# A change to a kernel

A Trainium2 kernel in raw Bass. Each change is traced through the code before it is run; then its result is given, and at the end why.

## The inputs

From the reference program:

~~~python
D_MODEL = 1024
BATCH = 1
SEQ = 512
DEPTH = 2
CHUNK = 64
HGRN_BLOCK = 16
SB_BLOCK = 128
N_EVEN = (DEPTH + 1) // 2
N_ODD = DEPTH // 2
A_HEADS = 4
A_DK = 128
A_DV = 128
A_QK = A_HEADS * A_DK
A_V = A_HEADS * A_DV
B_HEADS = 4
B_HD = 128
B_WIDTH = B_HEADS * B_HD
P_EVEN = 2 * A_QK + 2 * A_V + 3 * B_WIDTH
MIX_EVEN = A_V + B_WIDTH
C_HEADS = 8
C_DQK = 64
C_DV = 128
C_QK = C_HEADS * C_DQK
C_V = C_HEADS * C_DV
C_CONV = 4
P_ODD = 2 * C_QK + 2 * C_V + 2 * C_HEADS
FFN_DIM = 2816
FFN_CONV = 3
EPS = 1e-6
DEPTH_2 = 1
HEAD_DIM = 64
N_HEADS = D_MODEL // HEAD_DIM
N_HEADS_A = N_HEADS // 2
N_HEADS_B = N_HEADS - N_HEADS_A
DILATED_CONFIGS = ((128, 1), (512, 4), (2048, 16))
BLOCK = 128
KV_RANK = D_MODEL // 8
IDX_HEADS = 8
IDX_DIM = 64
IDX_SCALE = (IDX_HEADS * IDX_DIM) ** -0.5
TOPK_MAX = 256
D_FF = -(-8 * D_MODEL // (3 * 256)) * 256
D_IN = sum(SPLITS)
_drawn_inputs = setup_inputs
def setup_inputs(seed=0):
    out = dict(first_inputs(seed))
    for name, value in second_inputs(seed + 1).items():
        if name != "x":
            out[name + "_2"] = value
    return out
def setup_inputs(seed=0):
    import zlib
    import numpy as np
    out = dict(_drawn_inputs(seed))
    spreads = {}
    factors = {'norm_mix_g': 4.187,
     'norm_ffn_g': 4.337,
     'hgrn_norm_g': 7.382,
     'odd_conv_b': 7.48,
     'odd_norm_g': 8.0,
     'ffn_conv_b': 5.152,
     'b_ada_2': 3.361,
     'g_attn_2': 3.771,
     'kv_norm_g_2': 8.0,
     'g_ffn_2': 8.0,
     'g_final_2': 2.791}
    for name, (base, spread) in spreads.items():
        noise = np.random.default_rng([zlib.crc32(name.encode()), seed]).standard_normal(out[name].shape)
        drawn = base * np.exp(spread * noise) if base else spread * noise
        out[name] = jnp.asarray(drawn.astype(out[name].dtype))
    for name, factor in factors.items():
        out[name] = (out[name] * factor).astype(out[name].dtype)
    return out
~~~

## The kernel

This version passes the check below. Parts that the changes do not touch are left out, as marked.

~~~python
from contextlib import ExitStack
import numpy as np
import concourse.bass as bass
from concourse import mybir
F32 = mybir.dt.float32
F32R = mybir.dt.float32r
U8 = mybir.dt.uint8
ALU = mybir.AluOpType
ACT = mybir.ActivationFunctionType
ds = bass.ds
P = 128
D = 1024
T = 512
KT = D // P
NTB = T // P
# ... lines 16 to 18 left out
CHUNK = 1024
RAW = 2
SPL = 4
TRI = sum(T - P * i for i in range(NTB))
# ... lines 23 to 26 left out
COLS = [("ada_b", 144), ("norm_mix_g", 16), ("norm_ffn_g", 16), ("hgrn_g", 4),
        ("oconv_w", 32), ("oconv_b", 8), ("onorm_g", 8), ("fconv_w", 132), ("fconv_b", 44),
        ("final_g", 8), ("g_attn", 8), ("kv_g", 1), ("g_ffn", 8), ("g_final", 8), ("eps", 1), ("gate_b", 2)]
COL = {}
NCOL = 0
for _name, _n in COLS:
    COL[_name] = NCOL
    NCOL += _n
# ... lines 35 to 41 stand in the diff
_g = (1, 1, 1, 1)
for _name, _n, _u in PHASES:
    N0[_name], G0[_name] = NCHUNK, _g
    NCHUNK += _n
    _g = tuple(a + b for a, b in zip(_g, _u))
ADA_EARLY = 16
ADA_SLOTS = 4
# ... lines 49 to 51 left out
OFF_J = [896, 1024, 512, 0]
BANK_I = [(0, 0), (1, 0), (2, 0), (1, 384)]
BANK_J = [(1, 384), (2, 0), (1, 0), (0, 0)]
def slopes():
    s = 2.0 ** (-8.0 * (np.arange(N_HEADS, dtype=np.float32) + 1.0) / N_HEADS)
# ... lines 57 to 60 left out
PIECES = [((0, 0, 0),), ((0, 1, 0), (0, 3, 384)), ((1, 0, 0),), ((1, 1, 0), (1, 3, 384)), ((0, 2, 0), (1, 2, 256))]
# ... lines 62 to 64 left out
EARLY_HEADS = 6
EARLY_ROUNDS = 6
CONST = [("ident", 128), ("ones", 128), ("neg_incl", 128), ("neg_ones", 128), ("after", 128),
# ... lines 68 to 74 left out
def constants():
    p = np.arange(128)[:, None]
    f = np.arange(128)[None, :]
    c = np.zeros((128, NCONST), np.float32)
    c[:, CST["ident"]:][:, :128] = (p == f)
    c[:, CST["ones"]:][:, :128] = 1.0
    c[:, CST["neg_incl"]:][:, :128] = -(p >= f).astype(np.float32)
# ... lines 82 to 114 left out
def build(nc, x_in, wstream, adastream, c_in, cols_in, const_in, mask_in, gatew_in, wiw_in, wuk_in, wuv_in, out):
    with ExitStack() as ctx:
        def sem(name):
            return ctx.enter_context(nc.semaphore(name))
        def sb(name, shape, dt=F32, where=ctx):
            return where.enter_context(nc.sbuf_tensor(name, shape, dt))
        X = sb("x_res", [P, KT, T])
        raw = sb("w_raw", [P, RAW, CHUNK])
        whi = [sb(f"w_hi{s}", [P, CHUNK], F32R) for s in range(SPL)]
        wlo = [sb(f"w_lo{s}", [P, CHUNK], F32R) for s in range(SPL)]
# ... lines 125 to 138 left out
        G = [ctx.enter_context(nc.psum_tensor(f"gemm{i}", [P, T], F32)) for i in range(4)]
# ... lines 140 to 142 left out
        def const(name, n=128, rows=P):
            return cst[0:rows, CST[name]:CST[name] + n]
        def col(name, i=0, n=1):
            return cols[:, ds(COL[name] + i, n)]
        with ExitStack() as r:
            Hhi = sb("h_hi", [P, KT, T], F32R, r)
            Hlo = sb("h_lo", [P, KT, T], F32R, r)
# ... lines 150 to 177 left out
        with ExitStack() as r:
# ... lines 179 to 199 left out
            with ExitStack() as gates:
                GMR = sb("o_gm_hilo", [PAIR, T], F32R, gates)
                GIR = sb("o_gi_hilo", [PAIR, T], F32R, gates)
        with ExitStack() as r:
            sb("b_over_h", [P, 2 * KT * T], F32, r)
            T2 = sb("b_t2", [P, 18, T], F32, r)
            VA = sb("b_va", [P, NTB, T], F32, r)
# ... lines 207 to 210 left out
            Z = [zmem[:, TRI * i:TRI * i + TRI] for i in range(3)] + [cact[:].rearrange("p m n -> p (m n)")[:, 0:TRI]]
            PS = sb("b_pt", [P, 2, TRI], F32, r)
# ... lines 213 to 239 left out
        w_split = sem("w_split")
        pe_done = sem("pe_done")
        gfree = [sem(f"gemm_free{i}") for i in range(4)]
# ... lines 243 to 251 left out
        hhi_ready = sem("h_hi_tiles")
        h_ready = sem("h_tiles")
# ... lines 254 to 260 left out
        S = {}
        def sig(name):
            if name not in S:
                S[name] = sem(name)
            return S[name]
# ... lines 266 to 271 left out
        def _(sp):
# ... lines 273 to 277 left out
            def weights(n, slot, wait):
                if wait:
                    sp.wait_ge(w_split, n - RAW + 1)
# ... lines 281 to 310 left out
            sp.wait_ge(h_ready, KT * 5)
            ahead(34, 45, 25)
            first = 4 * 45 + 2 * RAW
# ... lines 314 to 323 left out
        def _(pool):
            def split_at(n, it, u, wait):
                s = u % SPL
                pool.wait_ge(raw_loaded[u % RAW], 16 * (4 // RAW) * it + 16 * (u // RAW) + 16)
                if wait:
                    pool.wait_ge(pe_done, n - SPL + 1)
                    pool.tensor_tensor(pgate[:], pgate[:], pgate[:], ALU.mult)
                pool.tensor_scalar(whi[s][:], raw[:, u % RAW, :], 1.0, 0.0, ALU.mult, ALU.add).then_inc(w_hi_done, 1)
                pool.wait_ge(w_hi_done, n + 1)
                pool.tensor_tensor(wlo[s][:], raw[:, u % RAW, :], whi[s][:].bitcast(F32), ALU.subtract).then_inc(w_split, 1)
# ... lines 334 to 343 left out
        def _(pe):
            def three(out_ap, w_h, w_l, r_h, r_l, first, last):
                pe.matmul(out_ap, w_h, r_h, start=first, stop=False)
                pe.matmul(out_ap, w_h, r_l, start=False, stop=False)
                return pe.matmul(out_ap, w_l, r_h, start=False, stop=last)
            def tile_chunk(n, s, bank, uses):
                pe.wait_ge(w_split, n + 1)
                pe.wait_ge(gfree[bank], uses)
                for k in range(KT):
                    mm = three(G[bank][:], whi[s][:, k * P:(k + 1) * P], wlo[s][:, k * P:(k + 1) * P],
                               Hhi[:, k, :], Hlo[:, k, :], k == 0, k == KT - 1)
                mm.then_inc(pe_done, 1)
            def token_body(n, s0, uses, between=None):
                for u in range(4):
                    if u and between is not None:
                        between(u)
                    s = (s0 + u) % SPL
                    pe.wait_ge(w_split, n + u + 1)
                    for j in range(NTB):
                        if u == 0:
                            pe.wait_ge(gfree[j], uses[j])
                        for kk in range(2):
                            k = 2 * u + kk
                            a, b = Hhi[:, k, j * P:(j + 1) * P], Hlo[:, k, j * P:(j + 1) * P]
                            wh, wl = whi[s][:, kk * T:(kk + 1) * T], wlo[s][:, kk * T:(kk + 1) * T]
                            pe.matmul(G[j][:], a, wh, start=(k == 0), stop=False)
                            pe.matmul(G[j][:], a, wl, start=False, stop=False)
                            mm = pe.matmul(G[j][:], b, wh, start=False, stop=(k == KT - 1))
                    mm.then_inc(pe_done, 1)
            def first_tiles(phase, fill, count=2, before={}):
                for u in range(count):
                    pe.wait_ge(gfree[u], G0[phase][u])
                for k in range(KT):
                    if k in before:
                        before[k]()
                    pe.wait_ge(h_ready, KT * fill + k + 1)
                    for u in range(count):
                        if k == 0 and u % 2 == 0:
                            pe.wait_ge(w_split, N0[phase] + u + 2)
# ... lines 383 to 385 left out
                        if k == KT - 1:
                            mm.then_inc(pe_done, 1)
            def tiles(phase, bodies, done=0, wide=2):
                if done == 0 and phase in FILL:
# ... lines 390 to 392 left out
                    first = 1
                else:
                    first = 0
# ... lines 396 to 399 left out
            def down(phase, p_fill):
                with pe.Fori(0, 2) as i:
                    c = 0
                    for m in range(4):
                        k = 0
                        pe.wait_ge(gfree[m], i + G0[phase][m])
                        for nk in DOWN:
                            pe.wait_ge(w_split, 12 * i + N0[phase] + c + 1)
# ... lines 408 to 414 left out
                            mm.then_inc(pe_done, 1)
# ... lines 416 to 442 left out
            def bcast(ps, count, c0=0):
                pe.wait_ge(rstd_ready, count)
# ... lines 445 to 463 left out
            def stick_z(h):
                if h == 0:
                    for u in (2, 3):
                        pe.wait_ge(gfree[u], G0["even_out"][u])
# ... lines 468 to 472 left out
                for u in range(2):
                    pe.wait_ge(gfree[u], G0["even_in"][u] + (6 + h if h < 2 else 9))
# ... lines 475 to 479 left out
                if h == 2:
                    pe.wait_ge(sig("stick_evict"), 1)
                    pe.wait_ge(gfree[1], G0["even_in"][1] + 9)
# ... lines 483 to 609 left out
            pe.wait_ge(h_ready, KT * FILL["even_out"] + 7)
# ... lines 611 to 627 left out
            def output_gate(c):
                n = N0["odd_in"] + 16 + c
                pe.wait_ge(w_split, n + 1)
# ... lines 631 to 635 left out
                mm.then_inc(pe_done, 1)
# ... lines 637 to 640 left out
            def mscores(h):
                rows = slice(64 * (h % 2), 64 * (h % 2) + 64)
                if h == 0:
                    for u in range(4):
                        pe.wait_ge(gfree[u], G0["odd_out"][u])
# ... lines 646 to 685 left out
            def minv_spread(h):
# ... lines 687 to 694 left out
                src = GMR if h < EARLY_HEADS else GIR
                pe.matmul(M[1 + 2 * (h % 2)][:], SELR[:, h * P:(h + 1) * P], src[:], start=True, stop=True).then_inc(sig("minv_bc"), 1)
# ... lines 697 to 716 left out
            for c in range(2, 6):
                tile_chunk(N0["idx_in"] + c, (N0["idx_in"] + c) % SPL, c % 4, G0["idx_in"][c % 4] + c // 4)
            pe.wait_ge(sig("wi_split"), 1)
            for k in range(KT):
                w = slice(8 * k, 8 * k + 8)
                mm = three(M[0][0:8, :], wi_hi[:, w], wi_lo[:, w], Hhi[:, k, :], Hlo[:, k, :], k == 0, k == KT - 1)
            mm.then_inc(sig("wi_mm"), 1)
            def index_logits(h):
                rows = slice(64 * (h % 2), 64 * (h % 2) + 64)
                bk = M if h % 2 else G
                if h == 0:
                    for u in range(4):
                        pe.wait_ge(gfree[u], G0["attn_in"][u])
# ... lines 730 to 734 left out
                for j in range(NTB):
                    b, o = BANK_J[j]
                    mm = pe.matmul(bk[b][:, o:o + P * (j + 1)], T2[rows, h // 2, j * P:(j + 1) * P], T2[rows, 4, 0:P * (j + 1)],
# ... lines 738 to 741 left out
            for j in range(NTB):
                mm = pe.transpose(M[3][:, 8 * j:8 * j + 8], wirow[:, j * P:(j + 1) * P], const("ident")[0:8, 0:8])
            mm.then_inc(sig("wi_t"), 1)
            for h in range(1, 8):
                index_logits(h)
            pe.wait_ge(sig("ckv_sq"), 1)
            pe.wait_ge(sig("ix_relu"), 8)
# ... lines 749 to 775 stand in the diff
                    rows = slice(64 * a, 64 * a + 64)
                    b, o = PAIR_J[a][j]
                    if (a, j) == (1, 1):
                        pe.wait_ge(sig("att_half"), p + 1)
                    mm = pe.matmul(SB5[b][:, o:o + P * (j + 1)], T2[rows, q0 + p % 4, j * P:(j + 1) * P],
                                   T2[rows, k0 + p % 4, 0:P * (j + 1)], start=True, stop=True)
                    if (a, j) == (0, 1):
# ... lines 783 to 805 stand in the diff
                v = VA if p < 4 else VB
                for i in range(NTB):
                    for a in range(2):
                        h = 2 * (p % 4) + a
                        mm = pe.matmul(G[2][64 * a:64 * a + 64, i * P:T], v[:, i, 64 * h:64 * h + 64],
                                       PS[:, a, OFF_I[i]:OFF_I[i] + T - P * i], start=(i == 0), stop=(i == NTB - 1))
# ... lines 812 to 827 stand in the diff
            tiles("ffn2", 11)
            down("down2", 2)
            norm(6)
        @block.vector
        def _(dve):
            link = Link(dve, dve_step)
            diags = [0]
# ... lines 835 to 837 left out
            def ada_chunks(q, turn, us, c):
                if us[0] == 0:
                    dve.wait_ge(mod_added, q - 3)
                for u in us:
                    dve.wait_ge(ada_loaded[u], 16 * turn + 16)
# ... lines 843 to 847 left out
            def residual(n, m, bank, gate):
                dve.wait_ge(pe_done, n + 1)
                dve.scalar_tensor_tensor(out=X[:, ds(m, 1), :].rearrange("p a t -> p (a t)"), in0=G[bank][:], scalar=modv[:, ds(gate + m, 1)],
                                         in1=X[:, ds(m, 1), :].rearrange("p a t -> p (a t)"), op0=ALU.mult, op1=ALU.add).then_inc(gfree[bank], 1)
            def add_square(r, m, slot, first):
                dve.wait_ge(sq_ready, m + KT * r + 1)
                if first:
# ... lines 855 to 859 left out
            def inverse_rms(n, src):
                dve.wait_ge(rms_ready, src)
# ... lines 862 to 869 left out
            def norm(r, fill, g, shift_scale, first_gain=None):
# ... lines 871 to 891 left out
                def low(k):
                    dve.wait_ge(hhi_ready, KT * fill + k + 1)
                    b = shift_scale[0] + k
                    dve.scalar_tensor_tensor(out=Hlo[:, k, :], in0=work[:, k % 4, :], scalar=modv[:, b:b + 1],
                                             in1=Hhi[:, k, :].bitcast(F32), op0=ALU.add, op1=ALU.subtract).then_inc(h_ready, 1)
# ... lines 897 to 902 left out
            for bank in range(4):
                dve.memset(rms[:, bank:bank + 1], 0.0).then_inc(gfree[bank], 1)
# ... lines 905 to 913 left out
            def first_low(k):
                dve.wait_ge(hhi_ready, k + 1)
                dve.tensor_tensor(Hlo[:, k, :], work[:, k % 4, :], Hhi[:, k, :].bitcast(F32), ALU.subtract).then_inc(h_ready, 1)
# ... lines 917 to 952 left out
                    ins = dve.tensor_tensor(PP[h % 2][:, o], PP[h % 2][:, o], const("after"), ALU.mult)
# ... lines 954 to 1025 left out
            def stick_low(k, src):
                dve.wait_ge(hhi_ready, KT * 1 + k + 1)
                dve.tensor_tensor(Hlo[:, k, :], src, Hhi[:, k, :].bitcast(F32), ALU.subtract).then_inc(h_ready, 1)
# ... lines 1029 to 1044 left out
            def split_out(h):
                dve.wait_ge(hhi_ready, KT * 4 + h + 1)
                dve.tensor_tensor(Hlo[:, h, :], work[:, h % 4, :], Hhi[:, h, :].bitcast(F32), ALU.subtract).then_inc(h_ready, 1)
# ... lines 1048 to 1070 left out
            def ffn(phase, f, conv, group=None, turn=0, c=None, groups=11):
                def bodies(begin, end, ada):
                    with dve.Fori(begin, end) as i:
                        for jj in range(2):
# ... lines 1075 to 1077 left out
                            if conv is not None:
# ... lines 1079 to 1082 left out
                                dve.scalar_tensor_tensor(out=y[:, 2:T], in0=G[2 * jj][:, 0:T - 2], scalar=cols[:, ds(2 * i + conv + jj, 1)],
                                                         in1=y[:, 2:T], op0=ALU.mult, op1=ALU.add).then_inc(gfree[2 * jj], 1)
                            dve.wait_ge(z_ready, 2 * i + FT * f + jj + 1)
                            dve.wait_ge(pe_done, 4 * i + N0[phase] + 2 * jj + 2)
                            dve.tensor_tensor(work[:, 2 + jj, :], y, G[2 * jj + 1][:], ALU.mult).then_inc(gfree[2 * jj + 1], 1)
                            dve.wait_ge(phi_ready, 2 * i + FT * f + jj + 1)
                            dve.tensor_tensor(Plo[:, ds(2 * i + jj, 1), :].rearrange("p a t -> p (a t)"), work[:, 2 + jj, :],
                                              Phi[:, ds(2 * i + jj, 1), :].rearrange("p a t -> p (a t)").bitcast(F32),
                                              ALU.subtract).then_inc(p_ready, 1)
# ... lines 1092 to 1119 left out
            dve.tensor_tensor(gw_lo[:], gw_f[:], gw_hi[:].bitcast(F32), ALU.subtract).then_inc(sig("gw_split"), 1)
            dve.tensor_copy(SELR[:], SEL).then_inc(sig("sel_ready"), 1)
            with dve.Fori(0, 2) as i:
                link.inside(i, 8)
                for u in range(4):
                    y = QK[:, ds(4 * i + u, 1), :].rearrange("p a t -> p (a t)")
                    dve.wait_ge(sig("oy"), 4 * i + u + 1)
                    for tap in range(3):
# ... lines 1128 to 1132 left out
                        else:
                            ins.then_inc(gfree[u], 1)
# ... lines 1135 to 1141 left out
            dve.tensor_tensor(GA[:], GI[:], GB[:], ALU.subtract).then_inc(sig("gate_scans"), 1)
# ... lines 1143 to 1189 left out
            def variances(turn, heads):
                dve.wait_ge(sig("mabs"), turn)
# ... lines 1192 to 1195 left out
            def inverses(turn, pair):
                dve.wait_ge(sig("mrms"), turn)
                link(dve.reciprocal(GM[:], GA[:]))
                pair_rows(pair, GM[:]).then_inc(sig("minv"), 1)
            def normed_head(h):
                dve.wait_ge(sig("minv_bc"), h + 1)
                dve.wait_ge(sig("my"), h + 1)
                if h >= 4:
                    dve.wait_ge(h_ready, KT * 4 + h - 3)
# ... lines 1205 to 1240 left out
            dve.tensor_tensor(wi_lo[:], wi_f[:], wi_hi[:].bitcast(F32), ALU.subtract).then_inc(sig("wi_split"), 1)
# ... lines 1242 to 1276 left out
            link(dve.tensor_tensor(T2[:, 5, :], T2[:, 5, :], rstdps[:], ALU.mult))
            dve.tensor_scalar(T2[:, 5, :], T2[:, 5, :], col("kv_g"), None, ALU.mult).then_inc(sig("ckv_n"), 1)
# ... lines 1279 to 1292 left out
            def logits(g):
# ... lines 1294 to 1296 left out
                if g >= 4:
                    dve.wait_ge(sig("att_t"), 5 * (g // 2 - 2) + 5)
                for j in range(NTB):
                    b, o = PAIR_J[g % 2][j]
                    bi = BI[:, g % 4, 384 - P * j:T] if g < 8 else BI[:, g % 4, seg(j)]
                    ins = dve.tensor_tensor_reduce(Z[g % 4][:, seg(j)], SB5[b][:, o:o + P * (j + 1)], bi, 1.0, TAKEN, ALU.add, ALU.max,
# ... lines 1303 to 1305 left out
                dve.tensor_scalar(nmx[:, q:q + 4], mx[:, q:q + 4], -1.0, None, ALU.mult).then_inc(sig("att_m"), 1)
            def normalise(g):
                dve.wait_ge(sig("att_e"), g + 1)
                q = 4 * (g % 4)
                link(dve.reciprocal(rsm[:, q:q + 4], sm[:, q:q + 4]))
                for j in range(NTB):
                    ins = dve.tensor_scalar(Z[g % 4][:, seg(j)], Z[g % 4][:, seg(j)], rsm[:, q + j:q + j + 1], None, ALU.mult)
# ... lines 1313 to 1319 stand in the diff
            logits(1)
            normalise(0)
            normalise(1)
            logits(2)
            logits(3)
            for p in range(8):
# ... lines 1326 to 1332 stand in the diff
                        normalise(2 * p + 2 + a)
                    if p + 2 < 8:
                        logits(2 * p + 4 + a)
            pair_low(7)
            clear_squares()
            residual_tiles("attn_out", 5, 112)
            norm(6, 8, col("g_ffn", 0, 8), (120, 128))
            ffn("ffn2", 2, None)
# ... lines 1341 to 1343 left out
        def _(act):
# ... lines 1345 to 1356 left out
            def high_tiles(shift):
                for k in range(KT):
                    act.wait_ge(t_ready, scaled[0] + k + 1)
                    act.activation(Hhi[:, k, :], work[:, k % 4, :], ACT.Identity, bias=modv[:, shift + k:shift + k + 1]).then_inc(hhi_ready, 1)
# ... lines 1361 to 1381 left out
            for k in range(KT):
                act.wait_ge(sig("first_gain"), k + 1)
                act.wait_ge(sig("first_scaled"), k + 1)
                if k >= 4:
                    act.wait_ge(h_ready, k - 3)
                link(act.activation(work[:, k % 4, :], XN[:, k, :], ACT.Identity, scale=acol[:, k:k + 1], bias=modv[:, k:k + 1]))
                act.activation(Hhi[:, k, :], work[:, k % 4, :], ACT.Copy).then_inc(hhi_ready, 1)
            act.wait_ge(c_loaded[1], 16)
            act.activation(cact[:, 1, :], cact[:, 1, :], ACT.Silu).then_inc(cact_ready, 1)
            def empty(c, tile, scale=1.0):
                act.wait_ge(pe_done, N0["even_in"] + c + 1)
                act.activation(PT[:, tile, :], G[c % 4][:], ACT.Copy, scale=scale).then_inc(gfree[c % 4], 1)
            for c in range(8):
                empty(c, 8 + c)
            for u in range(4):
                act.wait_ge(gfree[u], G0["even_in"][u] + 2)
# ... lines 1398 to 1400 left out
            act.activation(rms[:, 30:31], cols[:, 0:1], ACT.Copy).then_inc(sig("lvl_qk"), 1)
            act.activation(KP, KK[:], ACT.Copy).then_inc(sig("kp_init"), 1)
            def tokens(i, c):
                act.wait_ge(pe_done, N0["even_in"] + c)
                for j in range(4):
                    act.activation(VT[:, i, j, :], G[j][:], ACT.Copy).then_inc(gfree[j], 1)
            def head_tile(c):
                act.wait_ge(pe_done, N0["even_in"] + 20 + c + 1)
                act.activation(PT[:, c // 2 + 4 * (c % 2), :], G[c % 2][:], ACT.Copy, scale=1.0 if c % 2 else float(P) ** -0.5).then_inc(gfree[c % 2], 1)
            def stick_soft(h):
# ... lines 1411 to 1413 left out
                for b in (2, 0, 1):
                    part, bank = stick_parts(h)[b]
# ... lines 1416 to 1428 left out
            def between_blocks(L):
# ... lines 1430 to 1432 left out
                for h in range(4):
                    act.wait_ge(sig("lvl_mm"), (18 if L == 8 else 22) + h + 1)
                    if L == 8:
                        act.activation(AO8[:, h, :], M[h][:, 0:256], ACT.Copy).then_inc(sig("lvl_copied"), 1)
                    else:
                        act.activation(AO9[:, h, :], M[h][:], ACT.Copy).then_inc(sig("lvl_copied"), 1)
            def scan_copy(h):
# ... lines 1440 to 1443 left out
                act.activation(PT[:, 8 + h, :], M[h % 3][:], ACT.Copy).then_inc(sig("hgrn_copied"), 1)
# ... lines 1445 to 1447 left out
            for u in range(4):
                act.wait_ge(gfree[u], G0["even_in"][u] + 4)
# ... lines 1450 to 1470 left out
            act.activation(PT[:, 0, :], SETS[0][0][:], ACT.Copy).then_inc(sig("stick_evict"), 1)
# ... lines 1472 to 1474 left out
            def stick_high(k, src):
                act.activation(Hhi[:, k, :], src, ACT.Copy).then_inc(hhi_ready, 1)
# ... lines 1477 to 1494 left out
            def squares(r, phase, gain=None):
                act.preload_act_table(ACT.Sqrt)
                with act.Fori(0, 2) as i:
                    for u in range(4):
                        act.wait_ge(gfree[u], i + G0[phase][u] + 1)
# ... lines 1500 to 1507 left out
            def ffn(phase, f, taps, bias):
                with act.Fori(0, 11) as i:
                    for jj in range(2):
                        y = work[:, jj, :]
                        j = 2 * i + jj
                        act.wait_ge(pe_done, 4 * i + N0[phase] + 2 * jj + 1)
                        act.wait_ge(gfree[2 * jj + 1], i + G0[phase][2 * jj + 1])
                        if taps is not None:
                            act.activation(y, G[2 * jj][:], ACT.Identity, bias=cols[:, ds(j + bias, 1)],
                                           scale=cols[:, ds(j + taps + 2 * FT, 1)]).then_inc(y_ready, 1)
                            act.wait_ge(gfree[2 * jj], i + G0[phase][2 * jj] + 1)
                            act.activation(y, y, ACT.Gelu_apprx_tanh).then_inc(z_ready, 1)
                        else:
                            act.activation(y, G[2 * jj][:], ACT.Silu).then_inc(z_ready, 1)
                            act.wait_ge(z_ready, j + FT * f + 1)
                            act.activation(rms[:, 30 + jj:31 + jj], y[:, 0:1], ACT.Copy).then_inc(gfree[2 * jj], 1)
                        act.wait_ge(gfree[2 * jj + 1], i + G0[phase][2 * jj + 1] + 1)
                        act.activation(Phi[:, ds(j, 1), :].rearrange("p a t -> p (a t)"), work[:, 2 + jj, :], ACT.Copy).then_inc(phi_ready, 1)
            ffn("ffn0", 0, COL["fconv_w"], COL["fconv_b"])
            squares(2, "down0")
            act.wait_ge(pe_done, N0["odd_in"])
# ... lines 1529 to 1532 left out
            with act.Fori(0, 2) as i:
                for u in range(4):
                    c = 4 * i + u
                    y = QK[:, ds(c, 1), :].rearrange("p a t -> p (a t)")
                    act.wait_ge(pe_done, c + N0["odd_in"] + 1)
                    act.activation(y, G[u][:], ACT.Identity, bias=cols[:, ds(c + COL["oconv_b"], 1)],
                                   scale=cols[:, ds(c + COL["oconv_w"] + 24, 1)]).then_inc(sig("oy"), 1)
            for u in range(4):
                act.wait_ge(gfree[u], G0["odd_in"][u] + 2)
# ... lines 1542 to 1545 left out
            act.activation(GF[:], M[2][32:40, :], ACT.Copy).then_inc(sig("gate_copied"), 1)
# ... lines 1547 to 1553 left out
            with act.Fori(0, 2) as i:
                act.wait_ge(pe_done, 4 * i + N0["odd_in"] + 12)
                for j in range(4):
                    act.activation(OV[:, j, ds(512 * i, 512)], G[j][:], ACT.Copy).then_inc(gfree[j], 1)
# ... lines 1558 to 1560 left out
            def numerators(h):
# ... lines 1562 to 1564 left out
                act.activation(sqt[:, h % 2, :], G[3][:], ACT.Square).then_inc(sig("msq"), 1)
                act.activation(NUM[:, h, :], G[3][:], ACT.Copy).then_inc(sig("mnum"), 1)
            def gate_out(c):
                act.wait_ge(pe_done, N0["odd_in"] + 16 + c + 1)
# ... lines 1569 to 1572 left out
            def roots(turn):
                act.wait_ge(sig("mvar"), turn)
                act.activation(GA[:], GB[:], ACT.Sqrt, scale=1.0 / P).then_inc(sig("mrms"), 1)
            def head_high(h):
                act.wait_ge(sig("mixo"), h + 1)
                act.activation(Hhi[:, h, :], work[:, h % 4, :], ACT.Copy).then_inc(hhi_ready, 1)
# ... lines 1579 to 1598 left out
            act.wait_ge(pe_done, N0["idx_in"])
# ... lines 1600 to 1611 left out
            for c in range(6):
                act.wait_ge(pe_done, N0["idx_in"] + c + 1)
                if c == 5:
                    link(act.activation(sqt[:, 0, :], G[1][:], ACT.Square))
                act.activation(T2[:, c, :], G[c % 4][:], ACT.Copy).then_inc(gfree[c % 4], 1)
            act.activation(rms[:, 30:31], cols[:, 0:1], ACT.Copy).then_inc(sig("ckv_sq"), 1)
            act.wait_ge(sig("wi_mm"), 1)
            act.activation(wirow, M[0][0:8, :], ACT.Copy, scale=IDX_SCALE).then_inc(sig("wi_rows"), 1)
            act.wait_ge(sig("wi_t"), 1)
            act.activation(wi[:], M[3][:, 0:32], ACT.Copy).then_inc(sig("wi_ready"), 1)
            for h in range(8):
                bk = M if h % 2 else G
                act.wait_ge(sig("ix_mm"), h + 1)
                if h >= 2:
                    act.wait_ge(sig("ix_add"), h - 1)
                act.activation(Z[h % 2][:, 0:512], bk[0][:], ACT.Relu)
                act.activation(Z[h % 2][:, 512:1024], bk[1][:], ACT.Relu)
                act.activation(Z[h % 2][:, 1024:TRI], bk[2][:, 0:256], ACT.Relu).then_inc(sig("ix_relu"), 1)
            nrm[0] += 1
            act.wait_ge(norm_sum, nrm[0])
            act.activation(rms[:, 0:4], normps[:, 0:4], ACT.Sqrt, bias=col("eps"), scale=1.0 / P).then_inc(rms_ready, 1)
# ... lines 1633 to 1651 stand in the diff
                    o = slice(OFF_J[j], OFF_J[j] + P * (j + 1))
                    q = 4 * (g % 4) + j
                    ins = act.activation(Z[g % 4][:, o], Z[g % 4][:, o], ACT.Exp, bias=nmx[:, q:q + 1], accum_out=sm[:, q:q + 1])
                ins.then_inc(sig("att_e"), 1)
            def copy_turned(p):
                if p >= 1:
                    act.wait_ge(sig("att_o0"), p)
# ... lines 1659 to 1683 stand in the diff
            squares(5, "attn_out")
            norm(5, 8, 120, ACT.Silu)
            ffn("ffn2", 2, None, None)
            squares(6, "down2")
            root()
    return nc
def tile_chunks(w):
    m = w.shape[1] // 128
    return w.reshape(8, 128, m, 128).transpose(2, 1, 0, 3).reshape(m, 128, 1024)
def token_chunks(w):
    g = w.shape[1] // 512
    return w.reshape(4, 2, 128, g, 512).transpose(3, 0, 2, 1, 4).reshape(4 * g, 128, 1024)
def down_chunks(w):
    t = w.reshape(FT, 128, 8, 128).transpose(2, 1, 0, 3)
    out = np.zeros((8, 3, 128, 8, 128), w.dtype)
    out[:, 0], out[:, 1], out[:, 2, :, :6] = t[:, :, 0:8], t[:, :, 8:16], t[:, :, 16:22]
    return out.reshape(24, 128, 1024)
def pair_tiles(w):
    return w.reshape(D, 2, FT, 128).transpose(0, 2, 1, 3).reshape(D, 2 * FF)
def prepare(i):
    w = i["even_w_in"][0]
    qa, fa, ia, ga, qb, kb, vb = [w[:, 512 * n:512 * n + 512] for n in range(7)]
    o = i["odd_w_in"][0]
    b = i["w_in_2"][0]
# ... lines 1708 to 1718 stand in the diff
    def ada(a):
        return a.T.reshape(48, 128, 1024)
    adastream = np.concatenate([ada(i["ada_w"][0]), ada(i["ada_w"][1]), ada(i["w_ada_2"][0])], 0)
    adastream[0:16] = adastream[0:16].reshape(2, 8, 128, 1024).transpose(1, 0, 2, 3).reshape(16, 128, 1024)
    crow = np.stack([i["c"].reshape(1024), i["c_2"].reshape(1024)])
    cols = np.zeros((128, NCOL), np.float32)
    def put(name, v):
        v = np.asarray(v, np.float32).reshape(-1, 128).T
        cols[:, COL[name]:COL[name] + v.shape[1]] = v
    put("ada_b", np.concatenate([i["ada_b"].reshape(-1), i["b_ada_2"].reshape(-1)]))
# ... lines 1729 to 1736 left out
    def small(w_):
        n = w_.shape[1]
        return np.ascontiguousarray(w_.reshape(8, 128, n).transpose(1, 0, 2).reshape(128, 8 * n))
    gates = np.zeros((D, GW), o.dtype)
    gates[:, 0:8], gates[:, 32:40] = o[:, 3072:3080], o[:, 3080:3088]
    return {
        "x_in": np.ascontiguousarray(i["x"][0].T.reshape(8, 128, 512).transpose(1, 0, 2)),
        "wstream": wstream, "adastream": adastream, "c_in": np.ascontiguousarray(np.broadcast_to(crow, (128, 2, 1024))), "cols_in": cols, "const_in": c, "mask_in": m,
        "gatew_in": small(gates), "wiw_in": small(wi),
        "wuk_in": np.ascontiguousarray(i["w_uk_2"][0].reshape(4, 128, 128).transpose(2, 0, 1)),
        "wuv_in": np.ascontiguousarray(i["w_uv_2"][0].transpose(1, 0, 2).reshape(128, 512)),
    }
def kernel(**inputs):
# ... lines 1750 to 1752 left out
    arrays = prepare({name: np.asarray(value) for name, value in inputs.items()})
# ... lines 1754 to 1757 left out
    return np.ascontiguousarray(result.transpose(1, 0, 2).reshape(D, T).T.reshape(1, T, D))
~~~

## The check

Each version is built for the chip and then run in the instruction-level simulator with its race detector on. The run must end, and the outputs must be finite and agree with the reference within bounds. A version can fail by a data race, a semaphore race, a deadlock, NaN or inf, wrong values, a read of memory that it has not written, or a refusal by the build. The simulator fills memory that was never written with NaN and refuses most reads of bytes that still belong to an earlier tile. The race detector takes semaphore waits and drains, with what follows from them, as order. Queue order serves between TensorE's matmuls and transposes, except in the row-tile case below; on another engine it does not order a compute instruction's write after an earlier compute instruction's read, whatever the distance. It also counts as data races, when nothing orders them, two engines on one PSUM bank and 32-partition quadrant, reads included; two matmuls from different row tiles of one tiling mode into one bank and quadrant; and two Pool instructions in which different Q7 cores both read or both write the same 16 partitions, the cores being counted from each operand's start partition. A wait on an engine's compute instruction covers its earlier compute instructions. Most reads of SBUF or PSUM bytes last written under another tensor's name are refused, padding included.

## Change 1, to the kernel above

~~~diff
--- before.py
+++ after.py
@@ -35,7 +35,7 @@
 PHASES = [("even_in", 28, (9, 9, 5, 5)), ("even_out", 8, (2, 2, 2, 2)), ("ffn0", 44, (11, 11, 11, 11)),
           ("down0", 24, (2, 2, 2, 2)), ("odd_in", 24, (4, 4, 4, 4)), ("odd_out", 8, (2, 2, 2, 2)),
           ("ffn1", 44, (11, 11, 11, 11)), ("down1", 24, (2, 2, 2, 2)), ("idx_in", 6, (2, 2, 1, 1)),
-          ("attn_in", 16, (5, 5, 3, 3)), ("attn_out", 8, (2, 2, 2, 2)), ("ffn2", 44, (11, 11, 11, 11)),
+          ("attn_in", 16, (4, 7, 3, 2)), ("attn_out", 8, (2, 2, 2, 2)), ("ffn2", 44, (11, 11, 11, 11)),
           ("down2", 24, (2, 2, 2, 2))]
 N0, G0 = {}, {}
 NCHUNK = 0
@@ -749,27 +749,27 @@
             for j in range(NTB):
                 mm = pe.matmul(normps[:, j:j + 1], sqt[:, 0, j * P:(j + 1) * P], const("ones")[:, 0:1], start=True, stop=True)
             mm.then_inc(norm_sum, 1)
-            def attn_tiles(first):
-                for u in range(4):
-                    tile_chunk(N0["attn_in"] + first + u, (N0["attn_in"] + u) % SPL, u, G0["attn_in"][u] + first // 4)
-            attn_tiles(0)
+            def attn_tile(c, bank, use):
+                n = N0["attn_in"] + c
+                tile_chunk(n, n % SPL, bank, G0["attn_in"][bank] + use)
+            token_body(N0["attn_in"], N0["attn_in"], list(G0["attn_in"]))
             bc[0] += 1
             bcast(rstdps, bc[0])
-            attn_tiles(4)
+            for u in range(4):
+                attn_tile(4 + u, u, 1)
             pe.wait_ge(sig("ckv_n"), 1)
             for u in range(4):
                 pe.matmul(M[u][:], wuk[:, u, :], T2[:, 5, :], start=True, stop=True).then_inc(sig("kb_mm"), 1)
             for j in range(NTB):
                 pe.wait_ge(sig("kb_copied"), j + 1)
                 pe.matmul(M[j][:], T2[:, 5, j * P:(j + 1) * P], wuv[:], start=True, stop=True).then_inc(sig("vb_mm"), 1)
-            token_body(N0["attn_in"] + 8, N0["attn_in"] + 8, [g + 2 for g in G0["attn_in"]])
             def scores(p):
                 if p == 0:
                     pe.wait_ge(sig("vb_copied"), 4)
                     pe.wait_ge(gfree[3], G0["attn_out"][3])
                 else:
-                    if p == 4:
-                        pe.wait_ge(gfree[1], G0["attn_out"][1])
+                    if p >= 4:
+                        pe.wait_ge(gfree[1], G0["attn_in"][1] + 3 + p - 3)
                     pe.wait_ge(sig("att_z"), 2 * p)
                 q0, k0 = (10, 14) if p < 4 else (6, 0)
                 for a, j in SCORE_ORDER:
@@ -783,23 +783,39 @@
                         mm.then_inc(sig("att_half"), 1)
                     if j == 0:
                         mm.then_inc(sig(f"att_s{a}"), 1)
-            def turn(p, pieces):
-                for c in pieces:
-                    n = 5 * p + c
-                    pe.wait_ge(sig("att_p"), 2 * p + (1 if c < 2 else 2))
-                    if n < 2:
-                        pe.wait_ge(gfree[n], G0["attn_out"][n])
-                    else:
-                        pe.wait_ge(sig("att_c"), n - 1)
-                    for a, i, o in PIECES[c]:
-                        z = Z[(2 * p + a) % 4]
-                        for j in range(i, NTB):
-                            mm = pe.transpose(G[n % 2][:, o + P * (j - i):o + P * (j - i) + P],
-                                              z[:, OFF_J[j] + i * P:OFF_J[j] + (i + 1) * P], const("ident"))
-                    mm.then_inc(sig("att_t"), 1)
+            def turn_bank(n):
+                return G[0] if n < 20 else G[n % 2]
+            def turn(p, c):
+                n = 5 * p + c
+                pe.wait_ge(sig("att_p"), 2 * p + (1 if c < 2 else 2))
+                if n == 0:
+                    pe.wait_ge(gfree[0], G0["attn_out"][0])
+                elif n <= 20:
+                    pe.wait_ge(sig("att_c"), n)
+                else:
+                    pe.wait_ge(sig("att_c"), n - 1)
+                for a, i, o in PIECES[c]:
+                    z = Z[(2 * p + a) % 4]
+                    for j in range(i, NTB):
+                        mm = pe.transpose(turn_bank(n)[:, o + P * (j - i):o + P * (j - i) + P],
+                                          z[:, OFF_J[j] + i * P:OFF_J[j] + (i + 1) * P], const("ident"))
+                mm.then_inc(sig("att_t"), 1)
+            def query_part(u, first, count):
+                n = N0["attn_in"] + 12 + u
+                s = n % SPL
+                if first == 0:
+                    pe.wait_ge(w_split, n + 1)
+                    pe.wait_ge(gfree[1], G0["attn_in"][1] + 3 + u)
+                for k in range(first, first + count):
+                    mm = three(G[1][:], whi[s][:, k * P:(k + 1) * P], wlo[s][:, k * P:(k + 1) * P],
+                               Hhi[:, k, :], Hlo[:, k, :], k == 0, k == KT - 1)
+                if first + count == KT:
+                    mm.then_inc(pe_done, 1)
             def values(p):
                 if p == 0:
                     pe.wait_ge(gfree[2], G0["attn_out"][2])
+                elif p < 3:
+                    pe.wait_ge(sig("att_kept"), p)
                 else:
                     pe.wait_ge(h_ready, 56 + p)
                 pe.wait_ge(sig("att_c"), 5 * p + 5)
@@ -812,16 +828,29 @@
                         if i == NTB - 1:
                             mm.then_inc(sig(f"att_o{a}"), 1)
             scores(0)
-            for u in range(2):
-                tile_chunk(N0["attn_in"] + 12 + u, (N0["attn_in"] + u) % SPL, u, G0["attn_in"][u] + 3)
+            for u, (bank, use) in enumerate(((0, 2), (1, 2), (2, 2), (0, 3))):
+                attn_tile(8 + u, bank, use)
             scores(1)
-            for u in range(2):
-                tile_chunk(N0["attn_in"] + 14 + u, (N0["attn_in"] + 2 + u) % SPL, u, G0["attn_in"][u] + 4)
+            query_part(0, 0, KT)
             for p in range(8):
-                turn(p, (0, 1))
+                parts = p < 3
+                turn(p, 0)
+                if parts:
+                    query_part(p + 1, 0, 2)
+                turn(p, 1)
+                if parts:
+                    query_part(p + 1, 2, 2)
                 if p + 2 < 8:
                     scores(p + 2)
-                turn(p, (2, 3, 4))
+                turn(p, 2)
+                if parts:
+                    query_part(p + 1, 4, 2)
+                turn(p, 3)
+                if parts:
+                    query_part(p + 1, 6, 1)
+                turn(p, 4)
+                if parts:
+                    query_part(p + 1, 7, 1)
                 values(p)
             tiles("attn_out", 2)
             norm(5)
@@ -1313,7 +1342,8 @@
                 ins.then_inc(sig("att_p"), 1)
             def pair_low(k):
                 dve.wait_ge(hhi_ready, KT * 7 + k + 1)
-                dve.tensor_tensor(Hlo[:, k, :], G[2][:], Hhi[:, k, :].bitcast(F32), ALU.subtract).then_inc(h_ready, 1)
+                src = T2[:, 10 + k, :] if k < 2 else G[2][:]
+                dve.tensor_tensor(Hlo[:, k, :], src, Hhi[:, k, :].bitcast(F32), ALU.subtract).then_inc(h_ready, 1)
             for g in range(4):
                 bias(g)
             logits(0)
@@ -1326,7 +1356,10 @@
                 if p + 2 < 8:
                     bias(2 * p + 4)
                     bias(2 * p + 5)
-                if p >= 1:
+                if p == 3:
+                    pair_low(0)
+                    pair_low(1)
+                if p >= 3:
                     pair_low(p - 1)
                 for a in range(2):
                     if p + 1 < 8:
@@ -1633,19 +1666,23 @@
             def evict(chunk, bank, tile, scale=1.0):
                 act.wait_ge(pe_done, N0["attn_in"] + chunk + 1)
                 act.activation(T2[:, tile, :], G[bank][:], ACT.Copy, scale=scale).then_inc(gfree[bank], 1)
-            for u in range(4):
-                evict(u, u, 10 + u, 0.125)
-            for u in range(4):
-                evict(4 + u, u, 14 + u)
+            act.wait_ge(pe_done, N0["attn_in"] + 4)
+            for j in range(4):
+                act.activation(VA[:, j, :], G[j][:], ACT.Copy).then_inc(gfree[j], 1)
+            evict(4, 0, 10, 0.125)
+            evict(5, 1, 14)
+            evict(6, 2, 11, 0.125)
+            evict(7, 3, 15)
             for u in range(4):
                 act.wait_ge(sig("kb_mm"), u + 1)
                 act.activation(T2[:, u, :], M[u][:], ACT.Copy).then_inc(sig("kb_copied"), 1)
             for j in range(NTB):
                 act.wait_ge(sig("vb_mm"), j + 1)
                 act.activation(VB[:, j, :], M[j][:], ACT.Copy).then_inc(sig("vb_copied"), 1)
-            act.wait_ge(pe_done, N0["attn_in"] + 12)
-            for j in range(4):
-                act.activation(VA[:, j, :], G[j][:], ACT.Copy).then_inc(gfree[j], 1)
+            evict(8, 0, 12, 0.125)
+            evict(9, 1, 16)
+            evict(10, 2, 13, 0.125)
+            evict(11, 0, 17)
             def exps(g):
                 act.wait_ge(sig("att_m"), g + 1)
                 for j in range(NTB):
@@ -1659,25 +1696,35 @@
                     act.wait_ge(sig("att_o1"), p)
                 for c in range(5):
                     n = 5 * p + c
+                    bank = G[0] if n < 20 else G[n % 2]
                     act.wait_ge(sig("att_t"), n + 1)
                     if c < 4:
                         dst = PS[:, c // 2, 512 * (c % 2):512 * (c % 2) + 512]
-                        ins = act.activation(dst, G[n % 2][:], ACT.Copy)
+                        ins = act.activation(dst, bank[:], ACT.Copy)
                     else:
-                        ins = act.activation(PS[:, :, 1024:TRI], G[n % 2][:].rearrange("p (a t) -> p a t", a=2), ACT.Copy)
+                        ins = act.activation(PS[:, :, 1024:TRI], bank[:].rearrange("p (a t) -> p a t", a=2), ACT.Copy)
                     ins.then_inc(sig("att_c"), 1)
             def pair_high(k):
                 act.wait_ge(sig("att_o0"), k + 1)
                 act.wait_ge(sig("att_o1"), k + 1)
+                if k < 2:
+                    act.activation(T2[:, 10 + k, :], G[2][:], ACT.Copy).then_inc(sig("att_kept"), 1)
+                    return
+                if k == 2:
+                    act.wait_ge(pe_done, N0["attn_in"] + 16)
+                    act.wait_ge(sig("att_kept"), 2)
+                    for early_pair in range(2):
+                        act.activation(Hhi[:, early_pair, :], T2[:, 10 + early_pair, :], ACT.Copy).then_inc(hhi_ready, 1)
                 act.activation(Hhi[:, k, :], G[2][:], ACT.Copy).then_inc(hhi_ready, 1)
             exps(0)
             exps(1)
-            for u in range(4):
-                evict(12 + u, u % 2, 6 + u, 0.125)
+            evict(12, 1, 6, 0.125)
             for p in range(8):
                 if p + 1 < 8:
                     exps(2 * p + 2)
                 copy_turned(p)
+                if p < 3:
+                    evict(13 + p, 1, 7 + p, 0.125)
                 if p + 1 < 8:
                     exps(2 * p + 3)
                 pair_high(p)
@@ -1708,11 +1755,12 @@
     b_qa, b_ka, b_va, b_qb = [b[:, 512 * n:512 * n + 512] for n in range(4)]
     ckv, qi, ki, wi = b[:, 2048:2176], b[:, 2176:2688], b[:, 2688:2752], b[:, 2752:2760]
     heads = [a[:, 128 * h:128 * h + 128] for h in range(4) for a in (qb, kb)]
+    pairs = [a[:, 128 * h:128 * h + 128] for h in range(4) for a in (b_qa, b_ka)]
     chunks = [tile_chunks(np.concatenate([qa, fa], 1)), token_chunks(ia), tile_chunks(ga), token_chunks(vb), tile_chunks(np.concatenate(heads, 1)),
               tile_chunks(i["even_w_out"][0]), tile_chunks(pair_tiles(i["ffn_w_in"][0])), down_chunks(i["ffn_w_out"][0]),
               tile_chunks(o[:, 0:1024]), token_chunks(o[:, 1024:2048]), tile_chunks(o[:, 2048:3072]),
               tile_chunks(i["odd_w_out"][0]), tile_chunks(pair_tiles(i["ffn_w_in"][1])), down_chunks(i["ffn_w_out"][1]),
-              tile_chunks(np.concatenate([qi, ki, ki, ckv, b_qa, b_ka], 1)), token_chunks(b_va), tile_chunks(b_qb),
+              tile_chunks(np.concatenate([qi, ki, ki, ckv], 1)), token_chunks(b_va), tile_chunks(np.concatenate(pairs, 1)), tile_chunks(b_qb),
               tile_chunks(i["w_out_2"][0]), tile_chunks(pair_tiles(i["w_gu_2"][0])), down_chunks(i["w_down_2"][0])]
     wstream = np.concatenate(chunks, 0)
     assert wstream.shape[0] == NCHUNK
~~~

### Trace

1. Hunks in diff order.
- PHASES: `attn_in` per-bank uses go from (5,5,3,3) to (4,7,3,2).
- PE projections: `token_body` moves first, tiles 4 to 7 follow `bcast`, and the wait in `scores` for p>=4 changes.
- PE attention: `turn` is per piece, in G[0] for n<20. `query_part` works in G[1]. `values` has a new guard, `att_kept`.
- PE driver loop: chunks 8 to 11 follow `scores(0)`, and query parts sit between turns.
- DVE: `pair_low` reads T2[10+k] for k<2; pairs 0 and 1 are deferred to p==3.
- ACT: evictions are reordered, VA is written earlier, the copy bank changes, and `pair_high` stores into T2[10], T2[11].
- Host: chunk order becomes idx (6), b_va (4), pairs (8), b_qb (4).

2. Chunk numbers. N0["attn_in"] = 28+8+44+24+24+8+44+24+6 = 210. `[qi, ki, ki, ckv]` is 512+64+64+128 = 768 columns, six chunks. Then 4+8+4 = 16, as PHASES says. `pairs` gives qa0, ka0, qa1, ka1, and so on. ACT puts chunk 4 in tile 10, 5 in 14, 6 in 11, 7 in 15, 8 in 12, 9 in 16, 10 in 13, 11 in 17. `scores(p)` for p<4 reads 10+p and 14+p, which match; scale 0.125 is on the q tiles only.

3. Bank uses. Bank 0: token, 4, 8, 11 = 4. Bank 1: token, 5, 9, 12, 13, 14, 15 = 7. Bank 2: token, 6, 10 = 3. Bank 3: token, 7 = 2. `attn_tile(8 + u, bank, use)` has uses 2, 2, 2, 3, and `query_part` waits `G0["attn_in"][1] + 3 + u`. Each equals the earlier evictions of that bank. The counts agree, so later phases start from correct bases.

4. Weight slots. `token_body` starts at 210%4 = 2 and `attn_tile` uses n%4; `query_part` also uses n%SPL. Pool splits n after `pe_done` reaches n-3. Chunk 13 stays in its slot until its k=7 group increments `pe_done`, so a split slot is not overwritten while parts remain. `token_body` increments four times, and ACT's wait for N0+4 fits.

5. Are score operands ready? `scores(0)` waits `gfree[3]` at attn_in+2, chunk 7's eviction, and that covers ACT's chunks 4 to 6 too. It also waits `vb_copied` 4. `scores(2)` needs tiles 12 and 16: before it, `turn(0,0)` waits `gfree[0]` at +4, chunk 11's eviction, ACT's last of that group. For p=4 the wait is +4, chunk 12 in tile 6; p=5 waits +5 for tile 7; p=7 waits +7 for chunk 15 in tile 9. Every q tile is covered.

6. G[0] turns. n=0 waits for chunk 11's eviction. n=1 to 20 wait `att_c` n, so the previous copy of G[0] is complete. n=20 is p=4, c=0, again G[0]. n=21 goes to G[1] after `att_c` 20; ACT queued evict(15) at p=2, before the copy that makes 20, and a wait on an engine's compute instruction covers its earlier compute instructions. n=22 returns to G[0] after `att_c` 21, the copy of n=20. ACT selects the same bank by `n < 20`. n=39 is G[1], and `values(7)` waits `att_c` 40 before `tiles("attn_out", 2)` writes either bank.

7. Can split accumulation in G[1] lose partial sums? k==0 alone has start=True, at `query_part(u, 0, 2)`; parts 2, 4, 6, 7 continue k=2..7. Interleaved turns for n<20 write G[0], and values write G[2]. The complete SB5 list is left out. The old code interleaved scores with turns in both G[0] and G[1], with no guard between those and scores, so the printed schedule is consistent with scores living elsewhere. No printed write to G[1] intervenes: p=0..2 only cover n<=14.

8. Does the single turn bank form a cycle? At p=0, `turn(0,1)` waits `att_c` 1. ACT reaches that copy after exps(1), evict(12), exps(2). exps(2) needs logits(2), whose scores(1) was already issued; DVE runs it before its loop. evict(12) needs `query_part(0,0,8)`, issued before turn(0,0). At p=1, exps(4) needs logits(4), from scores(2) at PE p=0 and `att_t` 5. At p=3, exps(8) needs logits(8), issued by DVE at p=2, after `att_t` 15, which PE produced at p=2. evict(13+p) needs only k=7 after `turn(p,4)`. The chain advances.

9. G[2]. values(0) waits for chunk 10's eviction. values(1) waits `att_kept` 1, values(2) waits 2; ACT is the only reader for those pairs. values(3) waits `h_ready` 59, reached after `pair_low(0)`, (1), (2). DVE reaches these at p==3. They need `hhi_ready` 57, 58, 59 from ACT's pair_high(2) at p=2, which needs exps(7), and logits(7) ran at DVE p=1. No cycle arises. ACT and DVE reads of G[2] for k=2 are separated by `hhi_ready`.

10. T2[10] and T2[11] reused. Their score readers are scores(0) and scores(1); `att_o0`/`att_o1` at 1 and 2 lie later on PE and cover them. ACT's own reads at k==2 have `att_kept` >= 2. DVE's reads follow `hhi_ready`, which covers the T2 writes. Both operands are fp32 in SBUF with shape [128,512]. Last trip, k=7: G[2] read by both, as wait 64 implies.

11. Could early Hhi writes disturb chunk 15? ACT waits `pe_done` N0+16 = 226 at k==2; chunk 15 finishes at PE p=2 before values(2). Thus all projection readers of Hhi and Hlo finish first. DVE's Hlo writes follow `hhi_ready`. FILL 7 counts still come in order 0, 1, 2, ..., 7.

12. VA written earlier. Formerly this write came after `ckv_n`, through PE; now it follows only `ix_relu` 8 and the token matmuls. Would a DVE scratch use of VA be exposed? DVE lines 1242 to 1276 and the view definitions are left out, and no printed line uses VA that way. `wirow`, if it shares storage, was consumed by PE transposes before the token matmuls. VA's consumer, values(0), follows PE's gfree waits on later ACT evictions, hence the copies.

13. `bcast` and M banks. kb matmuls still wait `ckv_n`, after DVE reads `rstdps`. vb and `kb_copied` waits are unchanged. G[0..3] were released by `ix_relu` 8 before token matmuls, and `bcast` sits between projections with its own wait.

14. Forecast: no ordering hole or wrong count appears in the printed lines. The riskiest new access is the overwrite of Hhi[0..1] while query chunks still read it, closed by `act.wait_ge(pe_done, N0["attn_in"] + 16)`. The residual doubt is any unseen use of VA. A pass is expected.

Verdict before the run: it passes the check (chance of passing: 85 in 100).

### Result

The version passed the check. It also gave the right result on a Trainium2 chip.

## Why change 1 passed

A near version failed with a data race:

~~~text
RaceCondition: Single-core race (core 0)
WRITE(h_hi) without proper synchronization with prior op READ(h_hi) which is PE instruction #5967, but this WRITE is only synchronized with PE instructions through #5960.
Prior Instruction I-4936 :  PE Matmult out=[dt.float32@gemm1_set:[[512, 128], [1, 512]]] in=[dt.float32r@h_hi_set:[[4096, 128], [1, 512]], dt.float32r@w_lo0_set:[[1024, 128], [1, 128]]] start_tensor_calc=False stop_tensor_calc=False tile_size=(128, 128) tile_position=(0, 0) 
[cut]
~~~

From that version to this one:

~~~diff
--- before.py
+++ after.py
@@ -815,4 +815,6 @@
                 if p == 0:
                     pe.wait_ge(gfree[2], G0["attn_out"][2])
+                elif p < 3:
+                    pe.wait_ge(sig("att_kept"), p)
                 else:
                     pe.wait_ge(h_ready, 56 + p)
@@ -1341,5 +1343,6 @@
             def pair_low(k):
                 dve.wait_ge(hhi_ready, KT * 7 + k + 1)
-                dve.tensor_tensor(Hlo[:, k, :], G[2][:], Hhi[:, k, :].bitcast(F32), ALU.subtract).then_inc(h_ready, 1)
+                src = T2[:, 10 + k, :] if k < 2 else G[2][:]
+                dve.tensor_tensor(Hlo[:, k, :], src, Hhi[:, k, :].bitcast(F32), ALU.subtract).then_inc(h_ready, 1)
             for g in range(4):
                 bias(g)
@@ -1354,5 +1357,8 @@
                     bias(2 * p + 4)
                     bias(2 * p + 5)
-                if p >= 1:
+                if p == 3:
+                    pair_low(0)
+                    pair_low(1)
+                if p >= 3:
                     pair_low(p - 1)
                 for a in range(2):
@@ -1702,4 +1708,12 @@
                 act.wait_ge(sig("att_o0"), k + 1)
                 act.wait_ge(sig("att_o1"), k + 1)
+                if k < 2:
+                    act.activation(T2[:, 10 + k, :], G[2][:], ACT.Copy).then_inc(sig("att_kept"), 1)
+                    return
+                if k == 2:
+                    act.wait_ge(pe_done, N0["attn_in"] + 16)
+                    act.wait_ge(sig("att_kept"), 2)
+                    for early_pair in range(2):
+                        act.activation(Hhi[:, early_pair, :], T2[:, 10 + early_pair, :], ACT.Copy).then_inc(hhi_ready, 1)
                 act.activation(Hhi[:, k, :], G[2][:], ACT.Copy).then_inc(hhi_ready, 1)
             exps(0)
~~~

The change lets query chunks 14 and 15 read `Hhi` and `Hlo` after attention pairs have already finished, and each pair's result goes into those same tiles. Chunks 13 to 15 run in parts during p = 0, 1 and 2.

The near version wrote `Hhi[:, k, :]` from `G[2]` right after `att_o0` and `att_o1`. Its message names a PE read of `h_hi` with `w_lo0` into `gemm1`. Among the chunks from 210 on that go to bank 1 alone, with `Hhi` as the 512-column operand, only 224 (224 % 4 = 0, query part u = 2, p = 1) uses slot 0. After `values(0)` come four transposes of `turn(1, 0)`, then the three k = 0 matmuls. Counted from #5960, the third is #5967. The write is likely `pair_high(0)`; the message does not print it.

Here pairs 0 and 1 are parked in T2[10] and T2[11]. `act.wait_ge(pe_done, N0["attn_in"] + 16)` then holds every `Hhi` write until chunk 15 has completed. The DVE calls to `pair_low` start at p == 3 and follow `hhi_ready`, so `Hlo` is covered too. `att_kept` keeps PE from overwriting `G[2]` before the parking copy.

The deciding rule comes from the stated check and the message: a write needs a semaphore order after another engine's earlier read.

The trace in hindsight. The forecast was right. Step 11 decided it: all projection readers finish before the wait for 226 passes, which is the hazard that the near version ran into.

Step 13 is false in "G[0..3] were released by `ix_relu` 8": the index logits use banks 0, 1 and 2 only. `G[3]` is freed by chunk 3's eviction, through `gfree[3]`, which `token_body` waits for. The conclusion stands.

Step 7 rested on the left-out `SB5` list and step 12 on left-out VA lines. The pass settles both doubts for the simulator, and the chip gave the right result.

To carry over. When projection work is split up and moved past the point where its input tile is reused for results, check that each engine's overwrite waits for the last projection read, and that results parked meanwhile have their own guard before their PSUM bank is rewritten.
